# A change to a kernel

A Trainium2 kernel in raw Bass. Each change is traced through the code before it is run; then its result is given, and at the end why.

## The inputs

From the reference program:

~~~python
D_MODEL = 1024
BATCH = 1
SEQ = 512
DEPTH = 2
HEAD_DIM = 64
ROT_DIM = HEAD_DIM // 4
ROPE_THETA = 500000.0
A_HEADS = (D_MODEL // 2) // (2 * HEAD_DIM)
B_HEADS = (D_MODEL // 2) // HEAD_DIM
KV_LORA = D_MODEL // 4
IDX_HEADS = 4
IDX_DIM = 64
TOPK_MAX = 256
QBLOCK = 128
C_WIDTH = D_MODEL // 2
CONV_W = 3
POOL_WINDOWS = (2, 4, 8, 16)
POOL_WIDTH = D_MODEL // 2
POOL_GROUP = POOL_WIDTH // len(POOL_WINDOWS)
MEM_LEN = 256
X_HEADS = 4
X_HEAD_DIM = D_MODEL // 8
D_FF = 4 * D_MODEL
EPS = 1e-6
N_EVEN = (DEPTH + 1) // 2
N_ODD = DEPTH // 2
EVEN_SPLITS = (A_HEADS * 2 * HEAD_DIM, A_HEADS * 2 * HEAD_DIM, A_HEADS * 2 * HEAD_DIM,
               B_HEADS * HEAD_DIM, KV_LORA, IDX_HEADS * IDX_DIM, IDX_DIM, IDX_HEADS)
EVEN_IN = sum(EVEN_SPLITS)
ODD_SPLITS = (C_WIDTH, C_WIDTH, C_WIDTH, POOL_WIDTH)
ODD_IN = sum(ODD_SPLITS)
DEPTH_2 = 1
CHUNK = 64
D_MIX = D_MODEL
GROUP_W = D_MIX // 4
SB_HEADS = 4
SB_HEAD_DIM = GROUP_W // SB_HEADS
SB_BLOCK = 128
RG_BLOCKS = 4
def setup_inputs(seed=0):
    out = dict(first_inputs(seed))
    for name, value in second_inputs(seed + 1).items():
        if name != "x":
            out[name + "_2"] = value
    return out
def setup_inputs(seed=0):
    import zlib
    import numpy as np
    out = dict(_drawn_inputs(seed))
    spreads = {}
    factors = {'g_xattn': 4.033,
     'gq_x': 4.012,
     'gk_x': 3.884,
     'gq_b': 3.889,
     'gk_b': 3.334,
     'norm_ffn_g_2': 2.744}
    for name, (base, spread) in spreads.items():
        noise = np.random.default_rng([zlib.crc32(name.encode()), seed]).standard_normal(out[name].shape)
        drawn = base * np.exp(spread * noise) if base else spread * noise
        out[name] = __import__('jax').numpy.asarray(drawn.astype(out[name].dtype))
    for name, factor in factors.items():
        out[name] = (out[name] * factor).astype(out[name].dtype)
    return out
~~~

## The kernel

This version passes the check below. Parts that the changes do not touch are left out, as marked.

~~~python
from contextlib import ExitStack
import concourse.bass as bass
from concourse import mybir
ALU = mybir.AluOpType
ACT = mybir.ActivationFunctionType
AX = mybir.AxisListType.X
F32 = mybir.dt.float32
I32 = mybir.dt.int32
U32 = mybir.dt.uint32
F32R = mybir.dt.float32r
BF16 = mybir.dt.bfloat16
P = 128
D = 1024
S = 512
KT = D // P
TT = S // P
# ... lines 17 to 27 left out
        self.sem = k.ctx.enter_context(k.nc.semaphore(name))
        self.base = 0
    def at(self, n):
        return self.base + n
# ... lines 32 to 35 left out
        self.sem = k.ctx.enter_context(k.nc.semaphore(name))
        self.count = 0
    def step(self, eng, ins):
        self.count += 1
        ins.then_inc(self.sem, 1)
        eng.wait_ge(self.sem, self.count)
# ... lines 42 to 65 left out
class Core:
    def __init__(self, nc, ctx, ins, out):
        self.nc, self.ctx, self.ins, self.out = nc, ctx, ins, out
# ... lines 69 to 72 left out
        self.ident = self.sb("ident", [P, P])
# ... lines 74 to 76 left out
        self.eps = self.sb("eps", [P, 1])
        self.psum = ctx.enter_context(nc.psum_tensor("psum", [P, 8, 512], F32))
# ... lines 79 to 84 left out
        self.input_rounded = Signal(self, "input_rounded")
        self.input_split = Signal(self, "input_split")
        self.bank_full = Signal(self, "bank_full")
        self.bank_free = Signal(self, "bank_free")
        self.small_loaded = Signal(self, "small_loaded")
# ... lines 90 to 93 left out
        self.turned = Signal(self, "turned")
        self.turned_even = Signal(self, "turned_even")
        self.turned_odd = Signal(self, "turned_odd")
        self.squares = Signal(self, "squares")
        self.roots = Signal(self, "roots")
# ... lines 99 to 110 left out
        self.pool_made = Signal(self, "pool_made")
# ... lines 112 to 121 left out
    def sb(self, name, shape, dtype=F32, ctx=None):
        self.tensors += 1
        return (ctx or self.ctx).enter_context(self.nc.sbuf_tensor(f"{name}_{self.tensors}", shape, dtype))
    def col(self, name, i, n=1):
        r, at = self.place[name]
        return self.cols[:, r, at + i:at + i + n]
# ... lines 128 to 160 left out
        at = 0
# ... lines 162 to 180 left out
    for at in (512, 1536, 1024):
# ... lines 182 to 190 left out
    for at, width in SECOND_UNITS:
# ... lines 192 to 327 left out
def norm_and_turn(k, x, tiles, gain, dst, y=None):
# ... lines 329 to 379 left out
def attention_products(k, pe, units, probs, attnT, comps):
    n = len(units)
    def scores(u):
# ... lines 383 to 385 left out
        for c in range(comps):
            last = un["mask"] is None
            ins = pe.matmul(score_bank(k, units, u, c), un["q"][c], un["k"][c], start=True, stop=last)
            if not last:
                ident, mask, col0 = un["mask"]
# ... lines 391 to 436 left out
def attention(k, units, scale, neg_lambda=None, probs=None):
    n = len(units)
    comps = 2 if neg_lambda is not None else 1
    with ExitStack() as ctx:
# ... lines 441 to 447 left out
        with k.block() as block:
# ... lines 449 to 487 left out
            def _(act):
                for u in range(n):
# ... lines 490 to 492 left out
                    for c in range(comps):
                        act.activation(probs[:, u % 2, c, 0:units[u]["keys"]], score_bank(k, units, u, c), ACT.Exp,
                                       bias=neg[:, u % 2, c:c + 1], scale=scale,
# ... lines 496 to 501 left out
def dense_bank(k, pe, products, width, n, ring, split=False):
# ... lines 503 to 513 left out
class TileNorm:
    TURNED = 6
    def __init__(self, k, ctx, gain, dst, first=()):
# ... lines 517 to 552 left out
    def save_even(self, dve, t):
        k = self.k
        dve.wait_ge(k.turned.sem, k.turned.at(2 * t + 1))
        _, dst, gain = self.tiles[t]
# ... lines 557 to 559 left out
    def save_odd(self, act, t):
        k = self.k
        act.wait_ge(k.turned.sem, k.turned.at(2 * t + 2))
        _, dst, gain = self.tiles[t]
# ... lines 564 to 572 left out
def out_and_norm(k, mixT, ktiles, gain, dst, memT=None):
# ... lines 574 to 788 left out
def heads_norm(k, groups):
    with ExitStack() as ctx:
# ... lines 791 to 797 left out
        def squares(g):
# ... lines 799 to 854 left out
    ins, nc = k.ins, k.nc
# ... lines 856 to 863 left out
        at = 0
# ... lines 865 to 877 left out
    ins, nc = k.ins, k.nc
# ... lines 879 to 1005 left out
class CrossAttention:
# ... lines 1007 to 1016 left out
        def at(name, shape, dtype, offset):
            return k.nc.alloc_sbuf_tensor_at(f"cross{i}_{name}", shape, dtype, offset=start + offset)
# ... lines 1019 to 1039 left out
        at = 2 + 2 * (h % 2)
# ... lines 1041 to 1043 left out
    def project(self, pe, n, products, split_from=None):
        k = self.k
        bank = k.psum[:, n, :]
        for i, (lhsT, rhs) in enumerate(products):
            if split_from is not None:
                pe.wait_ge(k.input_split.sem, k.input_split.at(split_from + i + 1))
# ... lines 1050 to 1061 left out
    def sum_squares(self, pe):
        k = self.k
        pe.wait_ge(k.turned_even.sem, k.turned_even.at(self.MT))
        pe.wait_ge(k.squares.sem, k.squares.at(self.MT + 4))
# ... lines 1066 to 1101 left out
    def products(self, pe, u):
        k, MT = self.k, self.MT
        pe.wait_ge(k.unit_split.sem, u + 1)
        for t, (products, _) in enumerate(token_banks(k, u, self.memory, tiles=MT)):
            self.project(pe, t, products, 0 if t == 0 else None)
        pe.wait_ge(k.unit_split.sem, u + 2)
        for h, (products, _) in enumerate(feature_banks(k, u + 1, self.tokens)):
            self.project(pe, MT + h, products, KT if h == 0 else None)
            if h == 2:
                self.turn_keys(pe)
        pe.wait_ge(k.unit_split.sem, u + 3)
        of_values = [products for products, _ in token_banks(k, u + 2, self.memory, tiles=MT)]
        self.project(pe, MT + 4, of_values[0])
        self.sum_squares(pe)
        self.scores(pe, 0)
        self.scores(pe, 1)
        self.project(pe, MT + 5, of_values[1])
        for h in range(4):
            self.turn_probs(pe, h)
            if h + 2 < 4:
                self.scores(pe, h + 2)
            self.values(pe, h)
    def save_query(self, act, h):
# ... lines 1125 to 1127 left out
        act.activation(self.sq[:, h, :], k.psum[:, self.MT + h, :], ACT.Square).then_inc(k.squares.sem, 1)
    def exponents(self, act, h):
# ... lines 1130 to 1133 left out
        for t in range(TT):
            n = h * TT + t
            ins = act.activation(self.probs[:, h % 2, t, :], self.score_banks(h)[:, t, :], ACT.Exp,
                                 bias=self.neg[:, h % 2, t:t + 1], scale=self.factor_q[:, n:n + 1],
                                 accum_out=self.sums[:, h % 2, t:t + 1])
        ins.then_inc(k.probs_ready.sem, 1)
    def save_turned_first(self, act, h):
# ... lines 1141 to 1144 left out
        act.activation(self.probsT[:, h % 2, 0, :], k.psum[:, 0, :], ACT.Copy).then_inc(k.turned_odd.sem, 1)
# ... lines 1146 to 1149 left out
    def on_scalar(self, act, u):
        k, MT = self.k, self.MT
        for c in range(KT):
            act.activation(self.memory.high[:, c], self.memory.whole[:, c], ACT.Copy, scale=self.gain[:, c:c + 1])\
               .then_inc(k.input_rounded.sem, 1)
        k.round_unit(act, u + 1)
        for c in range(KT):
            self.tokens[:, c].round(act).then_inc(k.input_rounded.sem, 1)
        for t in range(MT):
            act.wait_ge(k.dve_made.sem, k.dve_made.at(t + 1))
            act.activation(self.sq[:, t, :], self.kk[:, t, :], ACT.Square).then_inc(k.squares.sem, 1)
        act.wait_ge(k.dve_made.sem, k.dve_made.at(MT + 1))
        act.activation(self.rms_k[:, :, :], self.ss_k[:, :, :], ACT.Sqrt, bias=k.eps[:, 0:1], scale=1.0 / P)\
           .then_inc(k.roots.sem, 1)
# ... lines 1164 to 1168 left out
        act.activation(self.rms_q[:, :], k.psum[:, self.SUMS, 0:4 * TT], ACT.Sqrt, bias=k.eps[:, 0:1], scale=1.0 / P)\
           .then_inc(k.roots.sem, 1)
# ... lines 1171 to 1209 left out
    def on_vector(self, dve, u):
        k, MT = self.k, self.MT
        for c in range(KT):
            dve.wait_ge(k.input_rounded.sem, k.input_rounded.at(c + 1))
            dve.scalar_tensor_tensor(out=self.memory.low[:, c], in0=self.memory.whole[:, c], scalar=self.gain[:, c:c + 1],
                                     in1=self.memory.high[:, c].bitcast(F32), op0=ALU.mult, op1=ALU.subtract)\
               .then_inc(k.input_split.sem, 1)
        k.rest_of_unit(dve, u + 1)
        for c in range(KT):
            dve.wait_ge(k.input_rounded.sem, k.input_rounded.at(KT + c + 1))
            self.tokens[:, c].rest(dve).then_inc(k.input_split.sem, 1)
# ... lines 1221 to 1223 left out
        for t in range(MT):
            dve.wait_ge(k.squares.sem, k.squares.at(t + 1))
            ins = dve.reduce_sum(self.ss_k[:, t, :], self.sq[:, t, :].rearrange("p (h w) -> p h w", w=P), AX)
        ins.then_inc(k.dve_made.sem, 1)
        dve.wait_ge(k.roots.sem, k.roots.at(1))
# ... lines 1229 to 1234 left out
        for t in range(MT):
            dve.wait_ge(k.turned.sem, k.turned.at(t + 1))
            dve.tensor_scalar(self.kT[:, :, t * P:(t + 1) * P], k.psum[:, t, :].rearrange("p (h w) -> p h w", w=P),
                              self.gk, None, ALU.mult).then_inc(k.turned_even.sem, 1)
        self.save_values(dve, 0)
        dve.wait_ge(k.roots.sem, k.roots.at(2))
# ... lines 1241 to 1266 left out
        ins = k.unit(u)[:, c].rest(dve)
# ... lines 1268 to 1338 left out
def even_projections(k, ctx, proj, kvb, unselected, lam):
# ... lines 1340 to 1368 left out
    def squares(t):
# ... lines 1370 to 1372 left out
    with k.block() as block:
# ... lines 1374 to 1424 left out
        def _(act):
            def evacuate(n, dst):
                act.wait_ge(k.bank_full.sem, k.bank_full.at(n + 1))
                act.activation(dst, bank(n, dst.shape[-1]), ACT.Copy).then_inc(k.bank_free.sem, 1)
# ... lines 1429 to 1435 left out
            def root_heads(g):
                act.wait_ge(E.summed, g + 1)
                act.activation(ss[:, g], ss[:, g], ACT.Sqrt, bias=k.eps[:, 0:1], scale=1.0 / 64).then_inc(E.rooted, 1)
# ... lines 1439 to 1444 left out
            for c in range(KT):
                act.activation(tokens.high[:, c], k.psum[:, c, :], ACT.Copy, scale=g_mix[:, c:c + 1])\
                   .then_inc(k.input_rounded.sem, 1)
# ... lines 1448 to 1511 left out
        def _(dve):
# ... lines 1513 to 1540 left out
            def invert_heads(g):
                dve.wait_ge(E.rooted, g + 1)
                dve.reciprocal(ss[:, g], ss[:, g]).then_inc(E.inverse, 1)
            k.rest_of_unit(dve, index_u)
            for c in range(KT):
                dve.wait_ge(k.input_rounded.sem, k.input_rounded.at(c + 1))
                dve.scalar_tensor_tensor(out=tokens.low[:, c], in0=k.psum[:, c, :], scalar=g_mix[:, c:c + 1],
                                         in1=tokens.high[:, c].bitcast(F32), op0=ALU.mult, op1=ALU.subtract)\
                   .then_inc(k.input_split.sem, 1)
# ... lines 1550 to 1631 left out
def even_mixer(k, held):
    with ExitStack() as ctx:
# ... lines 1634 to 1654 left out
        with k.block() as block:
            @block.sync
            def _(sp):
                sp.dma_start(k.x[:, :, :], k.ins["x"][0].rearrange("(t p) d -> p t d", p=P))\
                  .then_inc(k.small_loaded.sem, 16)
# ... lines 1660 to 1663 left out
    with k.block() as block:
        @block.vector
        def _(dve):
            dve.wait_ge(k.small_loaded.sem, k.small_loaded.at(16))
# ... lines 1668 to 1679 left out
def even_attention(k, a_tensors, b_tensors, unselected):
    AHEAD, TURNED, OUT = 3, 6, 7
# ... lines 1682 to 1687 left out
    with ExitStack() as ctx:
# ... lines 1689 to 1693 left out
        scored, negmax, probs_ready, inverse, scaled, mixed, turned, copied, out_ready, out_saved = (
            ctx.enter_context(k.nc.semaphore(f"pair_{what}"))
            for what in ("scored", "negmax", "probs_ready", "inverse", "scaled", "mixed", "turned", "copied",
                         "out_ready", "out_saved"))
# ... lines 1698 to 1711 left out
        with k.block() as block:
# ... lines 1713 to 1759 left out
            def _(act):
                def exponents(u):
# ... lines 1762 to 1764 left out
                    for c in range(2):
                        act.activation(probs[:, u % AHEAD, c, 0:units[u].keys], score_banks(u)[:, c, :], ACT.Exp,
                                       bias=neg[:, u % AHEAD, c:c + 1], accum_out=sums[:, u % AHEAD, c:c + 1])\
# ... lines 1768 to 1787 left out
            def _(dve):
# ... lines 1789 to 1791 left out
                def invert(u):
                    dve.wait_ge(probs_ready, 2 * u + 2)
                    dve.reciprocal(inv[:, u % 8, :], sums[:, u % AHEAD, :]).then_inc(inverse, 1)
# ... lines 1795 to 1826 left out
def odd_mixer(k, held):
    PAD, BANKS, POOLED = 16, 6, 6
    u = k.consumed
    with ExitStack() as ctx:
# ... lines 1831 to 1837 left out
        mixT = k.hT
# ... lines 1839 to 1842 left out
        with k.block() as block:
            @block.gpsimd
            def _(pool):
# ... lines 1846 to 1852 left out
                ins.then_inc(k.pool_made.sem, 1)
            @block.sync
            def _(sp):
                sp.dma_start(wp[:, :, :], k.ins["w_pool"][0].rearrange("g c d -> c g d"))\
                  .then_inc(k.small_loaded.sem, 16)
# ... lines 1858 to 1860 left out
            def _(pe):
                for j in range(4):
                    pe.wait_ge(k.unit_split.sem, u + j + 1)
                    for b, (products, width) in enumerate(feature_banks(k, u + j, tokens)):
                        dense_bank(k, pe, products, width, 4 * j + b, BANKS, j == 0 and b == 0)
                        if j == 1:
                            if b == 0:
                                pe.wait_ge(k.small_loaded.sem, k.small_loaded.at(16))
# ... lines 1869 to 1874 left out
            def _(act):
                for c in range(KT):
                    tokens[:, c].round(act).then_inc(k.input_rounded.sem, 1)
                k.round_unit(act, u + 1)
                k.round_unit(act, u + 2)
                for g in range(4):
                    act.wait_ge(product_ready, g + 1)
                    act.activation(mixT[:, 4 + g, :], k.psum[:, POOLED + g % 2, :], ACT.Copy,
                                   scale=k.col("pool_scale", g)).then_inc(product_saved, 1)
# ... lines 1884 to 1886 left out
            def _(dve):
                def pool_windows(g):
                    src = zd[:, g, :]
                    for r in range(g + 1):
                        dst = sums[:, r % 2, :]
# ... lines 1892 to 1909 left out
                for c in range(KT):
                    dve.wait_ge(k.input_rounded.sem, k.input_rounded.at(c + 1))
                    tokens[:, c].rest(dve).then_inc(k.input_split.sem, 1)
                dve.wait_ge(k.pool_made.sem, k.pool_made.at(1))
                for j in range(4):
                    k.rest_of_unit(dve, u + j + 1)
                    for b in range(4):
# ... lines 1917 to 1930 left out
                        else:
                            dve.tensor_tensor(mixT[:, b, :], bank, conv[:, b, :], ALU.mult).then_inc(k.bank_free.sem, 1)
# ... lines 1933 to 1947 left out
def stick_breaking(k, qT, kT, v, o, late, gain, dst):
# ... lines 1949 to 1951 left out
    with ExitStack() as ctx:
# ... lines 1953 to 1955 left out
        ident = k.sb("stick_ident", [P, P], BF16, ctx=ctx)
# ... lines 1957 to 1969 left out
        turned = k.attn_turned
# ... lines 1971 to 1977 left out
        before = [2 * sum(un.keys for un in units[:u]) for u in range(n)]
# ... lines 1979 to 1987 left out
        with k.block() as block:
# ... lines 1989 to 2031 left out
            def _(act):
# ... lines 2033 to 2040 left out
                for u in range(n):
                    act.wait_ge(powers.sem, powers.at(u + 1))
                    act.activation(s[u], s[u], ACT.Ln, bias=1.0).then_inc(logs.sem, 1)
# ... lines 2044 to 2067 left out
                act.activation(rms[:, :], ss[:, :], ACT.Sqrt, bias=k.eps[:, 0:1], scale=1.0 / 256)\
                   .then_inc(k.roots.sem, 1)
                act.wait_ge(k.turned.sem, k.turned.at(2))
                act.activation(dst[:, 1, :], k.psum[:, 1, :], ACT.Copy, scale=gain[:, 1:2]).then_inc(k.turned_odd.sem, 1)
# ... lines 2072 to 2077 left out
            def _(dve):
                k.dve.step(dve, dve.memset(zeros[:, :], 0.0))
                dve.tensor_copy(strict[:, :], k.strict[:, :])
                dve.tensor_copy(ident[:, :], k.ident[:, :]).then_inc(masks.sem, 1)
# ... lines 2082 to 2101 left out
                dve.wait_ge(k.roots.sem, k.roots.at(1))
# ... lines 2103 to 2106 left out
                dve.tensor_scalar(dst[:, 0, :], k.psum[:, 0, :], gain[:, 0:1], None, ALU.mult)\
                   .then_inc(k.turned_even.sem, 1)
# ... lines 2109 to 2131 left out
        ins = dve.scalar_tensor_tensor(out=out[:, back:], in0=bank[:, 0:S - back],
                                       scalar=k.col(weight, tiles * (3 - back) + c), in1=out[:, back:], op0=ALU.mult,
                                       op1=ALU.add)
# ... lines 2135 to 2147 left out
def feature_norm(k, o, group, width, gain, dst, sq, rms, factor=None):
    per_tile = 1 if width == 2 * P else 2 * P // width
    n = TT * per_tile
    roots = rms[:, 0, 0:n]
    spread = sq if per_tile > 1 else sq[:, 0:1, :]
    with k.block() as block:
# ... lines 2154 to 2177 left out
        def _(pe):
            pe.wait_ge(k.dve_made.sem, k.dve_made.at(1))
            for t in range(TT):
                for c in range(2):
                    squares = sq[:, c, t * P:(t + 1) * P]
# ... lines 2183 to 2204 left out
def second_projection(k, I):
    RING_BANKS, SIDE = 6, 6
    u = k.consumed
    with ExitStack() as ctx:
# ... lines 2209 to 2211 left out
        xc, a, mult, th = (k.hT[:, 2 * i:2 * i + 2, :] for i in range(4))
# ... lines 2213 to 2219 left out
        gate, rec, xbc, dt = I.rg_g, I.rg_x, I.xbc, I.dt
# ... lines 2221 to 2227 left out
        before = [sum(len(x) for x in banks[:j]) for j in range(len(banks) + 1)]
# ... lines 2229 to 2235 left out
        def bank_of(j, b):
            n = before[j] + b
            products, width = banks[j][b]
# ... lines 2239 to 2241 left out
        with k.block() as block:
            @block.gpsimd
            def _(pool):
                pool.memset(wbd, 0.0).then_inc(k.pool_made.sem, 1)
            @block.sync
            def _(sp):
                k.load_unit(sp, u + 2)
                sp.dma_start(I.small[:, 0:1], k.ins["m2_dt_bias_2"][0].unsqueeze(1)).then_inc(k.small_loaded.sem, 16)
                sp.wait_ge(k.pool_made.sem, k.pool_made.at(1))
                for i, name in enumerate(("rg_wa_2", "rg_wx_2")):
                    for c in range(2):
                        for n in range(2):
                            at = slice(64 * n, 64 * n + 64)
                            sp.dma_start(wbd[at, i, c, at], k.ins[name][0, 2 * c + n]).then_inc(k.small_loaded.sem, 16)
# ... lines 2256 to 2258 left out
            def _(pe):
                def gates(i):
                    if i == 0:
                        pe.wait_ge(k.bank_free.sem, saved(0, 1))
                        pe.wait_ge(k.small_loaded.sem, k.small_loaded.at(16 * 9))
# ... lines 2264 to 2269 left out
                for j in range(len(banks)):
                    pe.wait_ge(k.unit_split.sem, u + j + 1)
                    for b, (products, width) in enumerate(banks[j]):
# ... lines 2273 to 2276 left out
                        for i, (lhsT, rhs) in enumerate(products):
                            if i >= split:
                                split = i + 1
                                pe.wait_ge(k.input_split.sem, k.input_split.at(split))
# ... lines 2281 to 2288 left out
            def _(act):
                for c in range(KT):
                    tokens[:, c].round(act).then_inc(k.input_rounded.sem, 1)
# ... lines 2292 to 2309 left out
                def silu(c):
                    j, b = (1, c) if c < 4 else (2, c - 4)
                    act.wait_ge(k.bank_free.sem, saved(j, b))
                    act.activation(sig[c], xbc[:, c, :], ACT.Sigmoid).then_inc(silu_made.sem, 1)
# ... lines 2314 to 2327 left out
                act.activation(mult, mult, ACT.Sqrt, scale=-1.0).then_inc(factor_root.sem, 1)
# ... lines 2329 to 2341 left out
            def _(dve):
# ... lines 2343 to 2365 left out
                for c in range(KT):
                    dve.wait_ge(k.input_rounded.sem, k.input_rounded.at(c + 1))
                    tokens[:, c].rest(dve).then_inc(k.input_split.sem, 1)
# ... lines 2369 to 2372 left out
                dve.wait_ge(k.input_split.sem, k.input_split.at(KT))
# ... lines 2374 to 2405 left out
                dve.wait_ge(k.small_loaded.sem, k.small_loaded.at(16 * 9))
                dve.tensor_scalar(dt[:, :], full(2, 2), I.small[:, 0:1], None, ALU.add).then_inc(k.bank_free.sem, 1)
# ... lines 2408 to 2450 left out
BLOCK = 16
BLOCKS_T = P // BLOCK
def hgrn2(k, q, f, v, g, dst, scratch):
# ... lines 2454 to 2458 left out
    turned = Signal(k, "hg_turned")
# ... lines 2460 to 2470 left out
    with ExitStack() as ctx:
        key, prefix, suffix = scratch
        pair = k.sb("hg_pair", [P, P], ctx=ctx)
# ... lines 2474 to 2478 left out
        inner_f = early[:, 2 * S:].rearrange("p (c s) -> p c s", c=2)
# ... lines 2480 to 2486 left out
        steps = [(d, c) for d in range(BLOCK) for c in range(2)]
# ... lines 2488 to 2499 left out
        with k.block() as block:
            @block.gpsimd
            def _(pool):
# ... lines 2503 to 2508 left out
                pool.memset(inner_f[:, :, S:], 0.0)
# ... lines 2510 to 2516 left out
                for i in range(2, n):
                    d, c = steps[i]
# ... lines 2519 to 2525 left out
            def _(dve):
                dve.tensor_scalar(key[:, :, :], f[:, :, :], -1.0, 1.0, ALU.mult, ALU.add).then_inc(inputs_ready.sem, 1)
                dve.wait_ge(masks_ready.sem, masks_ready.at(1))
                k.dve.step(dve, dve.tensor_copy(inner_f[:, :, 0:S], f[:, :, :]))
                starts = [x.rearrange("p c (b l) -> p c b l", l=BLOCK)[:, :, :, 0:1]
                          for x in (inner_f[:, :, 0:S], first_f[:, :, :], f[:, :, :])]
# ... lines 2532 to 2534 left out
                for c in range(2):
                    dve.tensor_tensor_scan(suffix[:, c, ::-1], inner_f[:, c, S:0:-1], ends[:, ::-1], 0.0,
                                           ALU.mult, ALU.add)
                    ins = dve.tensor_tensor_scan(prefix[:, c, :], inner_f[:, c, 0:S], first_f[:, c, :], 0.0,
# ... lines 2539 to 2541 left out
                def pair_of(i):
                    d, c = steps[i]
# ... lines 2544 to 2549 left out
                def part_of(i):
                    d, c = steps[i]
# ... lines 2552 to 2576 left out
                k.dve.step(dve, dve.tensor_copy(whole, prefix.rearrange("p c (b l) -> p c b l", l=BLOCK)[:, :, :, BLOCK - 1]))
                dve.tensor_tensor(prefix, prefix, q[:, :, :], ALU.mult).then_inc(decayed.sem, 1)
# ... lines 2579 to 2585 left out
            def _(pe):
                def turn_in(source, bank):
                    for t in range(TT):
                        for c in range(2):
                            ins = pe.transpose(k.psum[:, bank + t // 2, (t % 2) * 256 + c * P:(t % 2) * 256 + (c + 1) * P],
                                               source[:, c, t * P:(t + 1) * P], k.ident[:, :])
# ... lines 2592 to 2610 left out
                def add_part(i):
                    d, c = steps[i]
                    pe.wait_ge(part_ready.sem, part_ready.at(i + 1))
                    pe.matmul(blocks(k.psum[:, c, :])[:, :, d:], k.ident[:, :], ring(parts, i), start=(d == 0),
                              stop=False, skip_group_check=True).then_inc(part_added.sem, 1)
                def carry_in(b):
                    pe.wait_ge(state_ready.sem, state_ready.at(2 * b))
                    for c in range(2):
                        for h in range(2):
                            rows = slice(64 * h, 64 * h + 64)
                            ins = pe.matmul(k.psum[rows, c, b * BLOCK:(b + 1) * BLOCK], states[rows, c, b % STATES, :],
                                            prefix[rows, c, b * BLOCK:(b + 1) * BLOCK], start=False,
# ... lines 2623 to 2644 left out
            def _(act):
# ... lines 2646 to 2662 left out
                    act.activation(keyT[:, 2 * half:2 * half + 2, :], k.psum[:, 2 + half, :].rearrange("p (t e) -> p t e", t=2),
                                   ACT.Copy).then_inc(turned_saved.sem, 1)
                for t in range(1, TT):
                    mask(t)
                act.wait_ge(carried.sem, carried.at(NB - 1))
# ... lines 2668 to 2675 stand in the diff
    spread, spread_saved, scored = k.roots, k.rstd, k.attn_ready
    masked, decayed, weighted = k.scores_ready, k.probs_ready, k.dve_made
    with ExitStack() as ctx:
        gate = k.sb("m2_gate", [P, TT, 256], ctx=ctx)
        four = k.sb("m2_four", [4, 3, S], ctx=ctx)
        small = k.sb("m2_rate", [4, 2], ctx=ctx)
        sel = k.sb("m2_sel", [4, 4, P], ctx=ctx)
        dtcs = k.sb("m2_dt_cs", [P, 3, TT, 4], ctx=ctx)
        xs = k.sb("m2_xs", [P, TT, 256], ctx=ctx)
        xd = k.sb("m2_xd", [P, TT, 256], ctx=ctx)
# ... lines 2686 to 2691 stand in the diff
        def score(h, t):
            bank = SCORES[h // 2] + (0, 1, 2, 1)[t]
            at = 3 * P if t == 3 else 0
            return k.psum[:, bank, at:at + S - t * P]
        def out_bank(h):
            return k.psum[:, h % 2, 0:TT * 64]
# ... lines 2698 to 2703 stand in the diff
            @block.sync
            def _(sp):
                sp.dma_start(small[:, 0:1], k.ins["m2_a_log_2"][0].unsqueeze(1)).then_inc(k.small_loaded.sem, 16)
                sp.wait_ge(k.small_loaded.sem, k.small_loaded.at(16))
                sp.dma_start(skip[:, :], k.ins["m2_d_2"][0].partition_broadcast(P)).then_inc(k.small_loaded.sem, 16)
                sp.wait_ge(k.small_loaded.sem, k.small_loaded.at(32))
            @block.tensor
            def _(pe):
# ... lines 2712 to 2715 left out
                def products(h):
                    pe.wait_ge(weighted.sem, weighted.at(h + 1))
                    if h == 0:
                        pe.wait_ge(small_saved.sem, small_saved.at(1))
                    elif h == 1:
                        pe.wait_ge(spread_saved.sem, spread_saved.at(4))
                    else:
                        pe.wait_ge(k.out_saved.sem, k.out_saved.at(h - 1))
                    for t in range(TT):
                        for s in range(t + 1):
                            ins = pe.matmul(out_bank(h)[:, t * 64:(t + 1) * 64], arg[h % 2][:, s, (t - s) * P:(t - s + 1) * P],
                                            xd[:, s, h * 64:(h + 1) * 64], start=(s == 0), stop=(s == t))
                    ins.then_inc(k.out_ready.sem, 1)
                for t in range(TT):
                    for c in range(2):
                        at = (t % 2) * 256 + c * P
                        ins = pe.transpose(k.psum[:, t // 2, at:at + P], xbc[:, c, t * P:(t + 1) * P], k.ident[:, :])
# ... lines 2733 to 2737 left out
                for i, a in enumerate((dt, cs)):
                    for t in range(TT):
                        at = (i * TT + t) * 4
                        ins = pe.transpose(k.psum[:, TURNED, at:at + 4], a[:, t * P:(t + 1) * P], k.ident[0:4, 0:4])
                ins.then_inc(small_turned.sem, 1)
                for h in range(4):
                    pe.matmul(k.psum[:, SPREAD[h], :], sel[:, h, :], cs, start=True, stop=True).then_inc(spread.sem, 1)
# ... lines 2745 to 2752 stand in the diff
                def exponents(h):
                    if h == 0:
                        dve.wait_ge(k.pool_made.sem, k.pool_made.at(1))
                    if h >= 2:
                        dve.wait_ge(k.out_ready.sem, k.out_ready.at(h - 1))
# ... lines 2758 to 2770 left out
                def save(h):
                    dve.wait_ge(k.out_ready.sem, k.out_ready.at(h + 1))
                    cols = slice(h * 64, (h + 1) * 64)
                    y = out_bank(h).rearrange("p (t e) -> p t e", t=TT)
                    dve.scalar_tensor_tensor(out=out[:, :, cols], in0=xs[:, :, cols], scalar=skip[:, h:h + 1], in1=y,
# ... lines 2776 to 2781 stand in the diff
                dve.wait_ge(z_gate.sem, z_gate.at(1))
                step(dve.tensor_tensor(gate[:, :, :], gate[:, :, :], z, ALU.mult))
                dve.wait_ge(small_turned.sem, small_turned.at(1))
                dve.tensor_copy(dtcs[:, 0:2, :, :], k.psum[:, TURNED, 0:32].rearrange("p (i t h) -> p i t h", i=2, t=TT))\
                   .then_inc(small_saved.sem, 1)
# ... lines 2787 to 2791 left out
                for h in range(4):
                    cols = slice(h * 64, (h + 1) * 64)
                    ins = dve.tensor_tensor(xd[:, :, cols], xs[:, :, cols],
                                            dtcs[:, 0, :, h:h + 1].broadcast_to([P, TT, 64]), ALU.mult)
# ... lines 2796 to 2798 left out
                dve.wait_ge(k.small_loaded.sem, k.small_loaded.at(32))
                exponents(2)
                save(0)
                weights(2)
                exponents(3)
# ... lines 2804 to 2812 stand in the diff
                act.wait_ge(k.small_loaded.sem, k.small_loaded.at(16))
                act.activation(small[:, 1:2], small[:, 0:1], ACT.Exp).then_inc(rate_ready.sem, 1)
                for half in range(2):
                    act.wait_ge(xs_turned.sem, xs_turned.at(half + 1))
                    act.activation(xs[:, 2 * half:2 * half + 2, :], k.psum[:, half, :].rearrange("p (t e) -> p t e", t=2),
# ... lines 2818 to 2823 left out
                for h in range(4):
                    act.wait_ge(masked.sem, masked.at(h + 1))
                    diagonal = arg[h % 2][:, :, 0:P]
                    act.activation(diagonal, diagonal, ACT.Exp)
                    for s in range(TT - 1):
# ... lines 2829 to 2838 stand in the diff
        I = SecondInputs()
        I.sb_o = k.sb("sb_o", [P, TT, 256], ctx=ctx)
        I.rg_x = k.sb("rg_x", [P, 2, S], ctx=ctx)
        I.rg_g = k.sb("rg_g", [P, 2, S], ctx=ctx)
        I.hg = k.sb("hg_qfvg", [P, 8, S], ctx=ctx)
        I.z = k.sb("m2_z", [P, TT, 256], ctx=ctx)
        I.xbc = k.sb("m2_xbc", [P, 6, S], ctx=ctx)
        I.dt = k.sb("m2_dt", [4, S], ctx=ctx)
        I.small = k.sb("m2_dt_bias", [4, 1], ctx=ctx)
        I.bounds = k.sb("hg_bounds", [P, 3, 2], ctx=ctx)
        inner = ctx.enter_context(ExitStack())
        I.sb_qk = k.sb("sb_qk", [P, 4, S], ctx=inner)
        I.sb_v = k.sb("sb_v", [P, TT, 256], ctx=inner)
        second_projection(k, I)
        mixT, hg, sb_o = k.hT, I.hg, I.sb_o
        stick_breaking(k, I.sb_qk[:, 0:2, :], I.sb_qk[:, 2:4, :], I.sb_v, sb_o[:, :, :],
                       mixT[:, :, :].rearrange("p c s -> p (c s)"), k.col("sb_norm_g_2", 0, 2), mixT[:, 0:2, :])
        inner.close()
        with ExitStack() as norm:
            squares, roots = (k.sb(name, [P, 2, S], ctx=norm) for name in ("rg_squares", "rg_roots"))
# ... lines 2859 to 2865 stand in the diff
FF = 1024
ROUNDS = S // P
MOST_EXTRA = 4 * S // P - 1
BLOCKS = EXPERTS + MOST_EXTRA
HALF = P // 2
NOT_CHOSEN = -4096.0
PER_EXPERT = 6
class Experts:
# ... lines 2874 to 2904 left out
    def make_bias(self, dve, e, par):
        T = self.tables
        dve.tensor_copy(T.bias_ones[:, par, :], T.bias_pick[:, bass.ds(e, 1)].broadcast_to([P, P]))\
           .then_inc(self.bias_ready, 1)
    def save_gather(self, dve, n, half, par):
        k, T = self.k, self.tables
        for b in range(2):
            dve.wait_ge(self.gathered, 2 * n + b + 1)
            f = 4 * half + 2 * b
            gain = T.gain[:, f:f + 2].unsqueeze(2).broadcast_to([P, 2, 2 * P])
# ... lines 2915 to 2976 left out
        for pair in range(2):
# ... lines 2978 to 2992 left out
        for pair in range(2):
# ... lines 2994 to 3005 left out
    def turn_act_half(self, pe, j):
        k, T = self.k, self.tables
        pe.wait_ge(self.act_ready, 4 * j + 4)
        for i in range(4):
            ins = pe.transpose(k.psum[:, 4, i * P:(i + 1) * P], T.act[:, i * P:(i + 1) * P], k.ident[:, :])
# ... lines 3011 to 3047 left out
        for pair in range(2):
# ... lines 3049 to 3053 left out
        turned = k.psum[:, 4, :].rearrange("p (pair h g s) -> p pair g h s", pair=2, h=2, g=2)
        home = T.actT[:, :, :].rearrange("p (pair g h) s -> p pair g h s", pair=2, g=2)
        ins = act.activation(home[:, 0, :, :, 0:HALF], turned[:, 0], ACT.Copy)
# ... lines 3057 to 3211 left out
        for pair in range(2):
# ... lines 3213 to 3229 left out
        for pair in range(2):
# ... lines 3231 to 3302 left out
class Extras:
    NC = (ROUNDS - 1) * EXPERTS
    def __init__(self, k, T, ctx):
# ... lines 3306 to 3313 left out
        spare = k.head_gain[:, :, :].rearrange("p a b -> p (a b)")
# ... lines 3315 to 3326 left out
        step = lambda ins: k.dve.step(dve, ins)
# ... lines 3328 to 3356 left out
        step = lambda ins: k.dve.step(dve, ins)
# ... lines 3358 to 3365 left out
        step = lambda ins: k.dve.step(dve, ins)
# ... lines 3367 to 3398 left out
            def step(i, b, j, first, last):
                if last and b == PER_ROUND - 1:
                    return
                for n in range(PER_EXPERT):
                    E.unit_used(sp, j, n, not (first and b == 0))
                    sp.dma_start(ring_view(k, n), expert_unit(k, PER_ROUND * i + b + 1, n)).then_inc(E.loaded[n], 16)
# ... lines 3405 to 3416 left out
            def step(i, b, j, first, last):
                half = is_half(pe, j)
                h = b % 2
                pair = (PER_ROUND // 2) * i + b // 2
                xg = T.xg[:, b // 2, :, h * P:(h + 1) * P]
                ahead = not (last and b >= 2)
                parted = not (first and b == 0)
                with pe.If(half):
                    E.wait_for_up(pe, j, 2 * pair + 2)
                    E.up_half(pe, j, wait_unit_of(i, b), xg, h, parted)
                with pe.Else():
                    E.wait_for_up(pe, j, 2 * pair + 2)
                    (E.up_parted if parted else E.up)(pe, j, wait_unit_of(i, b), xg, h)
                if ahead:
                    E.gather(pe, pair + 1, j + 2, h, 0, saved=2 * (j + 1) + 1)
                with pe.If(half):
                    E.turn_act_half(pe, j)
                with pe.Else():
                    if parted:
                        E.down_and_turn_parted(pe, j)
                    else:
                        E.turn_act(pe, j)
                if ahead:
                    E.gather(pe, pair + 1, j + 2, h, 1, saved=2 * (j + 1) + 2)
                with pe.If(half):
                    E.down_half(pe, j, wait_unit_of(i, b), h, parted)
                with pe.Else():
                    if parted:
                        E.down_parted(pe, j, h)
                    else:
                        E.down(pe, j, wait_unit_of(i, b), h)
# ... lines 3448 to 3454 left out
            def step(i, b, j, first, last):
                parted = not (first and b == 0)
                xg = T.xg[:, b // 2, :, (b % 2) * P:(b % 2 + 1) * P]
                with dve.If(is_half(dve, j)):
                    E.activate_half(dve, j, 0)
                    E.activate_half(dve, j, 1)
                    if parted:
                        E.count_half(dve, j)
                with dve.Else():
                    if parted:
                        E.activate_parted(dve, j, xg)
                    else:
                        for n in range(4):
                            E.activate(dve, j, n)
                if not (last and b >= 2):
                    E.save_gather(dve, j + 2, b % 2, 1 - b // 2)
                if not (first and b == 0) and not (last and b == PER_ROUND - 1):
                    E.make_bias(dve, j + 1, (b + 1) % 2)
                if b % 2 == 1 and not (last and b >= 1):
                    E.make_sel(dve, (PER_ROUND // 2) * i + b // 2 + 2)
                if first and b == 0:
                    for t in range(TT):
                        extras.fill(dve, t)
                    extras.filled = k.dve.count
                if first:
                    extras.find_rows(dve, b)
# ... lines 3481 to 3491 left out
            def step(i, b, j, first, last):
                parted = not (first and b == 0)
                xg = T.xg[:, b // 2, :, (b % 2) * P:(b % 2 + 1) * P]
                pair = (PER_ROUND // 2) * i + b // 2
                if first and b == 1:
                    act.wait_ge(k.stored.sem, k.stored.at(16))
                    act.wait_ge(k.dve.sem, extras.filled)
                with act.If(is_half(act, j)):
                    E.sigmoids_half(act, j)
                    E.save_act_half(act, j, parted)
                    E.save_down_half(act, j, j)
                with act.Else():
                    if parted:
                        E.act_parted(act, j, xg, 2 * pair + 2, 16 * (PER_ROUND * i + b + 1))
                    else:
                        E.sigmoids(act, j)
                        E.save_act(act, j)
                    E.save_down(act, j, j)
            in_rounds(act, step)
    k.stored.passed(16)
def extra_blocks(k, E, T, base):
    place = T.place
    T.place = place[:, :, EXPERTS:BLOCKS]
    with k.block() as block:
# ... lines 3516 to 3530 left out
        def _(sp):
# ... lines 3532 to 3538 left out
            sp.dma_start(k.x[:, :, :], k.x_rows).then_inc(k.small_loaded.sem, 16)
# ... lines 3540 to 3592 left out
def out_norm_and_route(k, T, base):
    BANKS, LOGITS, PLACES, COUNTS = 5, 5, 3, 4
    u = k.consumed
    with ExitStack() as ctx:
# ... lines 3597 to 3607 left out
        before = k.sb("before", [P, P], ctx=ctx)
# ... lines 3609 to 3622 left out
        with k.block() as block:
            @block.gpsimd
            def _(pool):
                pool.memset(up_bias, 0.0)
                pool.memset(down_bias, 0.0).then_inc(k.pool_made.sem, 1)
# ... lines 3628 to 3636 left out
                pool.memset(T.place[:, :, EXPERTS:BLOCKS], NOT_CHOSEN).then_inc(k.pool_made.sem, 1)
                pool.wait_ge(k.pool_made.sem, k.pool_made.at(2))
# ... lines 3639 to 3648 left out
            def _(sp):
                k.load_unit(sp, u + 2)
                sp.wait_ge(k.pool_made.sem, k.pool_made.at(1))
# ... lines 3652 to 3654 left out
                sp.dma_start(wr[:, :, :], k.ins["router_w_2"][0].rearrange("(k p) e -> p k e", p=P))\
                  .then_inc(k.small_loaded.sem, 16)
                sp.dma_start(br[:, :], k.ins["router_b_2"][0].partition_broadcast(P)).then_inc(k.small_loaded.sem, 16)
# ... lines 3658 to 3665 left out
            def _(pe):
                def route(t):
                    if t == 0:
                        pe.wait_ge(k.small_loaded.sem, k.small_loaded.at(32))
                    else:
                        pe.wait_ge(logits_saved, t)
                    pe.wait_ge(k.turned_even.sem, k.turned_even.at(t + 1))
                    pe.wait_ge(k.turned_odd.sem, k.turned_odd.at(t + 1))
# ... lines 3674 to 3677 left out
                def count(t):
                    pe.wait_ge(choice_ready, t + 1)
                    if t == 0:
                        pe.wait_ge(k.pool_made.sem, k.pool_made.at(2))
# ... lines 3682 to 3702 left out
            def _(act):
                for c in range(KT):
                    mix[:, c].round(act).then_inc(k.input_rounded.sem, 1)
# ... lines 3706 to 3730 left out
            def _(dve):
# ... lines 3732 to 3737 left out
                def choose(t):
                    dve.wait_ge(routed, t + 1)
                    if t == 0:
                        dve.wait_ge(k.small_loaded.sem, k.small_loaded.at(32))
                        dve.wait_ge(k.pool_made.sem, k.pool_made.at(2))
# ... lines 3743 to 3756 left out
                for c in range(KT):
                    dve.wait_ge(k.input_rounded.sem, k.input_rounded.at(c + 1))
                    mix[:, c].rest(dve).then_inc(k.input_split.sem, 1)
                pick = T.bias_pick[:, :]
                for n, (unit, t, half, (products, width)) in enumerate(banks):
                    if t == 0:
                        k.rest_of_unit(dve, unit + 1)
                    if n == 1:
                        step(dve.tensor_tensor(pick, k.ident[:, thirds[0]], k.ident[:, thirds[1]], ALU.add))
                        dve.tensor_tensor(pick, pick, k.ident[:, thirds[2]], ALU.add).then_inc(picked, 1)
# ... lines 3767 to 3804 left out
def combine_and_finish(k, T, base):
    with ExitStack() as ctx:
# ... lines 3807 to 3816 left out
        with k.block() as block:
# ... lines 3818 to 3826 left out
            def _(dve):
                def scale(t):
                    dve.wait_ge(k.roots.sem, k.roots.at(t + 1))
                    dve.reciprocal(rstd[:, t:t + 1], rms[:, t:t + 1]).then_inc(k.rstd.sem, 1)
# ... lines 3831 to 3833 left out
                dve.wait_ge(k.small_loaded.sem, k.small_loaded.at(32))
# ... lines 3835 to 3844 left out
            def _(act):
                for t in range(TT):
                    act.wait_ge(combined, 4 * t + 4)
                    act.activation(y[:, t, :], k.x[:, t, :], ACT.Square, accum_out=ss[:, t:t + 1])\
                       .then_inc(k.squares.sem, 1)
                    act.wait_ge(k.squares.sem, k.squares.at(t + 1))
                    act.activation(rms[:, t:t + 1], ss[:, t:t + 1], ACT.Sqrt, bias=k.eps[:, 0:1], scale=1.0 / D)\
                       .then_inc(k.roots.sem, 1)
            @block.sync
            def _(sp):
                sp.dma_start(gain[:, :], k.ins["final_norm_g_2"].partition_broadcast(P))\
                  .then_inc(k.small_loaded.sem, 16)
# ... lines 3857 to 3880 left out
    arrays, ins = {}, {}
# ... lines 3882 to 3884 left out
        ins[name] = nc.dram_tensor(f"in_{name}", a.shape, mybir.dt.from_np(a.dtype), kind="ExternalInput").ap()
# ... lines 3886 to 3889 left out
~~~

## The check

Each version is built for the chip and then run in the instruction-level simulator with its race detector on. The run must end, and the outputs must be finite and agree with the reference within bounds. A version can fail by a data race, a semaphore race, a deadlock, NaN or inf, wrong values, a read of memory that it has not written, or a refusal by the build. The simulator fills memory that was never written with NaN and refuses most reads of bytes that still belong to an earlier tile. The race detector takes semaphore waits and drains, with what follows from them, as order. Queue order serves between TensorE's matmuls and transposes, except in the row-tile case below; on another engine it does not order a compute instruction's write after an earlier compute instruction's read, whatever the distance. It also counts as data races, when nothing orders them, two engines on one PSUM bank and 32-partition quadrant, reads included; two matmuls from different row tiles of one tiling mode into one bank and quadrant; and two Pool instructions in which different Q7 cores both read or both write the same 16 partitions, the cores being counted from each operand's start partition. A wait on an engine's compute instruction covers its earlier compute instructions. Most reads of SBUF or PSUM bytes last written under another tensor's name are refused, padding included.

## Change 1, to the kernel above

~~~diff
--- before.py
+++ after.py
@@ -2668,8 +2668,7 @@
                 act.wait_ge(part_added.sem, part_added.at(n))
                 for c in range(2):
                     act.activation(dst[:, c, :], k.psum[:, c, :], ACT.Copy).then_inc(o_saved.sem, 1)
-        feature_norm(k, dst, pair[:, ::64], 64, "hg_norm_g_2", dst, inner_f[:, :, 0:S], prefix, factor=g[:, :, :])
-def mamba2(k, z, xbc, dt, out, spare):
+def mamba2(k, z, xbc, dt, out, spare, steps, steps_gate):
     TURNED, SPREAD, SCORES = 0, (5, 6, 7, 1), (2, 5)
     rate_ready, xs_turned, xs_saved, z_gate = k.act_made, k.pe_made, k.attnT_ready, k.squares
     cs_ready, small_turned, small_saved = k.negmax_ready, k.attn_turned, k.normalised
@@ -2686,6 +2685,12 @@
         skip = k.sb("m2_skip", [P, 4], ctx=ctx)
         later = k.sb("m2_later", [P, P], ctx=ctx)
         cs_all = k.sb("m2_cs_all", [P, 4, S], ctx=ctx)
+        squares = k.sb("hg_squares", [P, 2, S], ctx=ctx)
+        halves = k.sb("hg_halves", [P, 2], ctx=ctx)
+        roots = k.sb("hg_norm_roots", [P, TT, 2, 2], ctx=ctx)
+        steps_gain = k.col("hg_norm_g_2", 0, 2)
+        halves_made, steps_squared, steps_summed, steps_rooted, roots_spread = (
+            k.turned, k.turned_even, k.turned_odd, k.input_rounded, k.input_split)
         e, cs, zero = (four[:, i, :] for i in range(3))
         arg = [spare[:, TT * i:TT * i + TT, :] for i in range(2)]
         B, C = (xbc[:, 2:4, :], xbc[:, 4:6, :])
@@ -2698,6 +2703,10 @@
         with k.block() as block:
             @block.gpsimd
             def _(pool):
+                pool.memset(halves[:, :], 0.0).then_inc(halves_made.sem, 1)
+                pool.wait_ge(halves_made.sem, halves_made.at(1))
+                k.pool.step(pool, pool.memset(halves[0:64, 0:1], 1.0))
+                pool.memset(halves[64:128, 1:2], 1.0).then_inc(halves_made.sem, 1)
                 k.pool.step(pool, pool.memset(later[:, :], 0.0))
                 pool.affine_select(out=later[:, :], in_=later[:, :], compare_op=ALU.is_ge, fill=MASKED, base=0,
                                    pattern=[[1, P]], channel_multiplier=-1).then_inc(k.pool_made.sem, 1)
@@ -2745,8 +2754,23 @@
                 products(0)
                 pe.wait_ge(spread_saved.sem, spread_saved.at(3))
                 scores(1)
-                for h in range(1, 4):
-                    products(h)
+                products(1)
+                pe.wait_ge(halves_made.sem, halves_made.at(2))
+                pe.wait_ge(steps_squared.sem, steps_squared.at(1))
+                for t in range(TT):
+                    for c in range(2):
+                        at = (2 * t + c) * 2
+                        ins = pe.matmul(k.psum[:, 2, at:at + 2], squares[:, c, t * P:(t + 1) * P], halves[:, :],
+                                        start=True, stop=True)
+                ins.then_inc(steps_summed.sem, 1)
+                products(2)
+                products(3)
+                for c in range(2):
+                    pe.wait_ge(roots_spread.sem, roots_spread.at(c + 1))
+                    for t in range(TT):
+                        ins = pe.matmul(k.psum[:, 3 + c, t * P:(t + 1) * P], squares[:, c, t * P:(t + 1) * P],
+                                        k.ident[:, :], start=True, stop=True)
+                    ins.then_inc(steps_summed.sem, 1)
             @block.vector
             def _(dve):
                 step = lambda ins: k.dve.step(dve, ins)
@@ -2776,6 +2800,12 @@
                                              op0=ALU.mult, op1=ALU.add).then_inc(k.out_saved.sem, 1)
                 dve.memset(zero, 0.0)
                 step(dve.tensor_copy(sel[:, :, :], k.ident[0:4, 0:4].unsqueeze(2).broadcast_to([4, 4, P])))
+                dve.tensor_tensor(squares[:, :, :], steps, steps, ALU.mult).then_inc(steps_squared.sem, 1)
+                dve.wait_ge(steps_squared.sem, steps_squared.at(1))
+                for c in range(2):
+                    ins = dve.scalar_tensor_tensor(out=steps[:, c, :], in0=steps[:, c, :], scalar=steps_gain[:, c:c + 1],
+                                                   in1=steps_gate[:, c, :], op0=ALU.mult, op1=ALU.mult)
+                step(ins)
                 dve.wait_ge(rate_ready.sem, rate_ready.at(1))
                 step(dve.tensor_scalar(e, dt, small[:, 1:2], -1.0, ALU.mult, ALU.mult))
                 dve.tensor_tensor_scan(cs, e, zero, 0.0, ALU.add, ALU.add).then_inc(cs_ready.sem, 1)
@@ -2804,9 +2834,18 @@
                 save(1)
                 weights(3)
                 save(2)
+                dve.wait_ge(steps_rooted.sem, steps_rooted.at(1))
+                step(dve.reciprocal(roots[:, :, :, :], roots[:, :, :, :]))
+                for c in range(2):
+                    dve.tensor_copy(squares[:, c, :].rearrange("p (t h d) -> p t h d", t=TT, h=2),
+                                    roots[:, :, c, :].unsqueeze(3).broadcast_to([P, TT, 2, 64])).then_inc(roots_spread.sem, 1)
                 save(3)
                 dve.wait_ge(k.out_saved.sem, k.out_saved.at(4))
                 step(dve.tensor_tensor(out, out, gate[:, :, :], ALU.mult))
+                for c in range(2):
+                    dve.wait_ge(steps_summed.sem, steps_summed.at(c + 2))
+                    ins = dve.tensor_tensor(steps[:, c, :], steps[:, c, :], k.psum[:, 3 + c, :], ALU.mult)
+                step(ins)
             @block.scalar
             def _(act):
                 act.activation(gate[:, :, :], z, ACT.Sigmoid).then_inc(z_gate.sem, 1)
@@ -2829,10 +2868,14 @@
                         ins = act.activation(arg[h % 2][:, s, P:S - s * P], cs_all[:, h, (s + 1) * P:], ACT.Exp,
                                              bias=dtcs[:, 2, s, h:h + 1])
                     ins.then_inc(decayed.sem, 1)
+                act.wait_ge(steps_summed.sem, steps_summed.at(1))
+                act.activation(roots[:, :, :, :], k.psum[:, 2, 0:4 * TT].rearrange("p (t c h) -> p t c h", t=TT, c=2),
+                               ACT.Sqrt, bias=k.eps[:, 0:1], scale=1.0 / 64).then_inc(steps_rooted.sem, 1)
         for signal, count in ((rate_ready, 1), (xs_turned, 2), (xs_saved, 2), (z_gate, 1), (cs_ready, 1),
                               (small_turned, 1), (small_saved, 2), (spread, 4), (spread_saved, 4), (scored, 2),
                               (masked, 4), (decayed, 4), (weighted, 4), (k.out_ready, 4), (k.out_saved, 4),
-                              (k.pool_made, 1), (k.small_loaded, 32)):
+                              (k.pool_made, 1), (k.small_loaded, 32), (halves_made, 2), (steps_squared, 1),
+                              (steps_summed, 3), (steps_rooted, 1), (roots_spread, 2)):
             signal.passed(count)
 def second_mixer(k):
     with ExitStack() as ctx:
@@ -2859,7 +2902,7 @@
             feature_norm(k, I.rg_x, k.ones[:, 0:1], 256, "rg_norm_g_2", mixT[:, 2:4, :], squares, roots)
         scratch = [sb_o[:, :, :].rearrange("p (c t) d -> p c (t d)", c=2), I.rg_g[:, :, :], I.rg_x[:, :, :]]
         hgrn2(k, hg[:, 0:2, :], hg[:, 2:4, :], hg[:, 4:6, :], hg[:, 6:8, :], mixT[:, 4:6, :], scratch)
-        mamba2(k, I.z[:, :, :], I.xbc, I.dt[:, :], sb_o[:, :, :], hg)
+        mamba2(k, I.z[:, :, :], I.xbc, I.dt[:, :], sb_o[:, :, :], hg, mixT[:, 4:6, :], hg[:, 6:8, :])
         heads_norm(k, [(by_head(sb_o[:, :, :], P), by_head(sb_o[:, :, :], P), None)])
         turn(k, [([sb_o[:, t, c * P:(c + 1) * P] for t in range(TT)], mixT[:, 6 + c, :], k.col("m2_norm_g_2", c))
                  for c in range(2)])
~~~

### Trace

1. The hunks, in order.
- hgrn2 loses its closing `feature_norm`; `mamba2` gains `steps`, `steps_gate`.
- New SBUF tensors `squares` [P,2,512], `halves` [P,2], `roots` [P,4,2,2]; five signals borrowed from `k.turned`, `k.turned_even`, `k.turned_odd`, `k.input_rounded`, `k.input_split`.
- Pool: three memsets build `halves`.
- PE: eight sum matmuls into bank 2 after `products(1)`; eight spread matmuls into banks 3 and 4 after `products(3)`.
- DVE: squares, then `steps *= gain * gate`.
- DVE: reciprocal, broadcast into `squares`, final multiply by banks 3 and 4.
- ACT: Sqrt from bank 2 into `roots`.
- `passed` gains counts 2, 1, 3, 1, 2.
- Call site: `steps = mixT[:, 4:6, :]`, `steps_gate = hg[:, 6:8, :]`, and `spare` is still `hg`.

2. Does `steps_gate` overlap `arg`? `arg[1] = spare[:, 4:8, :]` covers `hg[:, 6:8, :]`. The gate is read by the two `scalar_tensor_tensor` instructions, closed by `step(ins)`, which increments and waits on DVE before anything later issues. `arg[1]` is written later on DVE (`exponents`, lines partly left out) and on ACT behind `masked.at(h + 1)`. ACT's earlier printed instructions write `gate`, `small`, `xs`. `step(ins)` closes it.

3. DVE neighbours. `squares = steps * steps` increments `steps_squared` to 1, and `dve.wait_ge(steps_squared.sem, steps_squared.at(1))` precedes the in-place overwrite of `steps`. Both inputs and the gain column start at partition 0. The bytes of `steps` were written by ACT's copies in hgrn2's block; the removed norm took only its own block's waits, and the block boundary lines are left out. No fault is visible here.

4. Pool. The zero memset increments to 1 and is waited for; `halves[0:64, 0:1]` is stepped; `halves[64:128, 1:2]` increments to 2. The race detector's rule on Q7 cores counts cores from each operand's start partition: the first memset gives partitions 64..79 to core 4, the third gives them to core 0. Two waits lie between them. The next instruction writes `later`, other bytes than `halves`, with no wait after the third memset; the rule as worded names the same 16 partitions and does not say whether disjoint bytes count. This stays a minor possibility.

5. Bank 2: do the sum matmuls overwrite scores still in use? `SCORES = (2, 5)`: heads 0 and 1 use banks 2, 3, 4, 3; heads 2 and 3 use 5, 6, 7, 6. The last reader of banks 2 to 4 is `weights(1)` (body left out), which signals `weighted`. `products(1)` starts with `pe.wait_ge(weighted.sem, weighted.at(2))` and precedes the new matmuls in PE's stream, so that read is complete. Columns: `at = (2t + c) * 2` runs 0, 2, ..., 14, width 2, filling 0..15. Each `start=True` clears bits, not data, per the Trainium skill, "PSUM — Partial Sum Buffer", and nothing accumulates. Operands are [128,128] and [128,2], full rows, one row tile.

6. ACT's read of bank 2. It waits `steps_summed.at(1)`, carried by the last of the eight matmuls; matmuls complete in program order according to the Trainium skill, "TensorE: Matmul & The Clock Gate". `products(2)` and `products(3)` write banks 0 and 1; the spread writes 3 and 4. After `weights(1)` no other engine touches bank 2. The view (t c h) of 16 columns matches `at + h`.

7. Is overwriting `squares` ordered after PE's reads? The chain is matmul, `steps_summed` 1, Sqrt, `steps_rooted` 1, DVE's wait, reciprocal with `step`, then the copies. Ordered. `roots` is fully written by the Sqrt before the reciprocal.

8. Values. The sum matmul gives out[token, h] = sum over features 64h..64h+63 of tile c, so `roots[token, t, c, h]` is the rms with scale 1/64. The copy sets `squares[token, c, t*128 + h*64 + d] = 1/rms`. A matmul with that block as `lhsT` and `ident` as `rhs` gives out[feature, token], placed at columns `t*128` of bank 3+c. `steps[feature, c, token]` times it is o·gain·gate/rms, the form `feature_norm(..., 64, ..., factor=g)` names. Eps keeps the reciprocal finite. The multiply has one PSUM input.

9. Banks 3 and 4. c=0: PE waits `roots_spread` 1, writes bank 3, `steps_summed` becomes 2; DVE waits `at(2)` and reads bank 3. c=1: PE waits 2, writes bank 4, count 3; DVE waits `at(3)`. DVE on bank 3 may overlap PE on bank 4, a different bank. The copy for c=1 writes `squares[:, 1]` while PE reads `squares[:, 0]`: disjoint bytes.

10. Deadlock? DVE order: `save(1)`, `weights(3)`, `save(2)`, wait `steps_rooted`. The Sqrt follows ACT's loop through h=3, which needs `masked.at(4)` from `exponents(3)`, issued earlier on DVE after `out_ready.at(2)` from `products(1)`. The Sqrt also needs the sum matmuls, which need only `steps_squared` and `halves_made`. `products(2)` needs `weighted.at(3)` and `out_saved.at(1)`; `products(3)` needs `weighted.at(4)` and `out_saved.at(2)`, both given before DVE's new wait. `save(3)` needs `products(3)`, which sits before PE's `roots_spread` wait. No cycle forms.

11. Semaphores. Each borrowed signal has one incrementing engine in this block: Pool, DVE, PE, ACT, DVE. None coincides with the printed aliases of `mamba2`. Increments total 2, 1, 3, 1, 2, as in `passed`. Can different increments meet one wait? `steps_summed` rises in matmul order; `halves_made` 2 follows a wait on 1; the two `roots_spread` increments come from DVE's queue, strict FIFO by the PSUM page cited in step 5. hgrn2's `turned` is a separate `Signal(k, "hg_turned")`.

12. Names and space. `squares`, `halves`, `roots` are each written under their own name before the first read (steps 3, 4, 6). Growth is 4096 + 8 + 64 bytes per partition; the total cannot be formed. One operand question remains: `k.hT`'s dtype is left out, and other code rounds matmul operands to F32R, so the new DVE writes into `mixT[:, 4:6]` cannot be checked against it. The new matmuls take F32 on all operands, `sb`'s default.

13. Weighing. No certain fault was found. The riskiest new access is the matmul write into bank 2 over the scores of heads 0 and 1, closed by `pe.wait_ge(weighted.sem, weighted.at(h + 1))` at h=1 inside `products(1)`; next is the gate read under `arg[1]`, closed by `step(ins)`. Residual risks, in order met: SBUF space at build, the Pool core rule of step 4, unseen readers of banks 2 to 4. The version is expected to pass.

Verdict before the run: it passes the check (chance of passing: 77 in 100).

### Result

The version failed with a data race.

~~~text
RaceCondition: Serialization hazard (Pool instruction with Q7 core 0 writing SBUF partitions 64-79 then Pool instruction with Q7 core 4 writing SBUF partitions 64-79): the earlier instruction is Pool instruction #144 and engine Pool is only synchronized with Pool instructions through #143 when the current instruction issues; two Q7 cores both reading, or both writing, the same 16 SBUF partitions at the same time can corrupt data and hang the Pool engine (seen on trn2 hardware). Make the Pool engine wait for the earlier instruction's completion before it issues the current one.
Earlier instruction:
I-13650 :  PL Memset wait:S[pool_order]>=29 out=[dt.float32@hg_halves_187_set+129:[[2, 64], [1, 1]]] mode=Const constant=1065353216  update:S[turned]++1
Current instruction:
I-13651 :  PL Memset out=[dt.float32@m2_later_184_set:[[128, 128], [1, 128]]] mode=Const constant=0  update:S[pool_order]++1
~~~

## Trying a fix

Step 4 met this fault but left it a minor possibility. Instruction #144 is the third `halves` memset, #145 would be the zeroing of `later`; partitions 64-79 pass from core 0 to core 4, different bytes notwithstanding. A Pool wait for `halves_made` 2 must separate them.

~~~diff
--- before.py
+++ after.py
@@ -2708,4 +2708,5 @@
                 k.pool.step(pool, pool.memset(halves[0:64, 0:1], 1.0))
                 pool.memset(halves[64:128, 1:2], 1.0).then_inc(halves_made.sem, 1)
+                pool.wait_ge(halves_made.sem, halves_made.at(2))
                 k.pool.step(pool, pool.memset(later[:, :], 0.0))
                 pool.affine_select(out=later[:, :], in_=later[:, :], compare_op=ALU.is_ge, fill=MASKED, base=0,
~~~

The added wait completes the third memset before `later` is zeroed, so no two Pool instructions remain in flight over partitions 64-79. It adds no increment, so the count of 2 in `passed` stands, and Pool depends only on its own memset, so no deadlock arises. The remaining risk is a second fault hidden behind this stop, such as an unseen reader of banks 2 to 4; the printed waits order those uses. Chance of passing: 85 in 100.

The patched version passed the check.

The run confirms that ordering this pair was enough for the check; the patched version was not run on a chip. The patch cures the fault with one wait and keeps the whole change. It gives up only the overlap of the third `halves` memset with the zeroing of `later`. The forecast that "the printed waits order those uses" of banks 2 to 4 rests partly on the left-out body of `weights`.

## Why change 1 failed

The deciding rule comes from the check's description: two Pool instructions in which different Q7 cores both read or both write the same 16 partitions need a wait or a drain between them, and different tensors are not exempt. Before the change, no Pool instruction of this block stood in front of the memset of `later`. The hazard is reported as seen on trn2 hardware, and the Trainium skill, "GPSIMD Engine Reference", states that consecutive Pool instructions are no barrier between cores.

The trace in hindsight. Step 4 reached the pair and let it go. It had the partitions and the missing wait, but left open whether the hazard needs shared bytes: "the rule as worded names the same 16 partitions and does not say whether disjoint bytes count." The check's rule is stated in partitions alone, so that doubt had no ground. Step 11 saw that `halves_made` 2 "follows a wait on 1" without noting that Pool itself never waits for 2. Step 13 found no certain fault, named the matmul write into bank 2 as the riskiest access, and listed this matter only among the residual risks, after SBUF space.

To carry over. When a change adds a Pool instruction, count its cores from each operand's start partition and compare them with every Pool instruction that no wait or drain orders against it, whatever tensor they touch. Where different cores both read, or both write, the same 16 partitions, Pool must be ordered after the earlier instruction's completion before it issues the later one. An increment that only another engine waits for does not by itself order the next Pool instruction.
